# A change to a kernel

A Trainium2 kernel in raw Bass. Each change is traced through the code before it is run; then its result is given, and at the end why.

## The inputs

From the reference program:

~~~python
D_MODEL = 1024
BATCH = 1
SEQ = 1024
DEPTH = 1
N_ATTN_HEADS = 8
HEAD_DIM = 64
ATTN_WIDTH = N_ATTN_HEADS * HEAD_DIM
CONV_GROUPS = 8
CONV_WIDTH = 512
CONV_K = 3
D_FF = 4 * D_MODEL
PLE_DIM = 256
Q_BLOCK = 128
EPS = 1e-6
SPLIT_SIZES = (ATTN_WIDTH, ATTN_WIDTH, ATTN_WIDTH, CONV_WIDTH, CONV_WIDTH, CONV_WIDTH, D_MODEL, D_MODEL)
SPLIT_POINTS = tuple(int(v) for v in np.cumsum(SPLIT_SIZES)[:-1])
D_IN = sum(SPLIT_SIZES)
DEPTH_2 = 2
N_MEM = 256
BLOCK_Q = 128
MIX_WIDTH = D_MODEL
MEM_WIDTH = D_MODEL // 4
MAIN_WIDTH = MIX_WIDTH - MEM_WIDTH
MEM_HEADS = 4
MEM_DIM = MEM_WIDTH // MEM_HEADS
MLA_V = 64
MLA_HEADS = MAIN_WIDTH // MLA_V
MLA_NOPE = 64
MLA_ROPE = 32
MLA_QK = MLA_NOPE + MLA_ROPE
Q_LORA = 384
KV_LORA = 256
ROPE_THETA = 10000.0
MAX_POS_OFFSET = 4096
FOX_DIM = 64
FOX_HEADS = MAIN_WIDTH // FOX_DIM
N_A = (DEPTH_2 + 1) // 2
N_B = DEPTH_2 // 2
A_IN = Q_LORA + KV_LORA + MLA_ROPE + MEM_WIDTH + MIX_WIDTH
_drawn_inputs = setup_inputs
def setup_inputs(seed=0):
    out = dict(first_inputs(seed))
    for name, value in second_inputs(seed + 1).items():
        if name != "x":
            out[name + "_2"] = value
    return out
def setup_inputs(seed=0):
    import zlib
    import numpy as np
    out = dict(_drawn_inputs(seed))
    spreads = {}
    factors = {'g_ple': 8.0,
     'norm_pre_2': 5.145,
     'norm_post_2': 7.744,
     'mem_norm_2': 8.0,
     'q_norm_a_2': 8.0,
     'kv_norm_a_2': 8.0}
    for name, (base, spread) in spreads.items():
        noise = np.random.default_rng([zlib.crc32(name.encode()), seed]).standard_normal(out[name].shape)
        drawn = base * np.exp(spread * noise) if base else spread * noise
        out[name] = __import__('jax').numpy.asarray(drawn.astype(out[name].dtype))
    for name, factor in factors.items():
        out[name] = (out[name] * factor).astype(out[name].dtype)
    return out
~~~

## The kernel

This version passes the check below. Parts that the changes do not touch are left out, as marked.

~~~python
from contextlib import ExitStack
import numpy as np
import concourse.bass as bass
from concourse import mybir
F32 = mybir.dt.float32
F32R = mybir.dt.float32r
I32 = mybir.dt.int32
ALU = mybir.AluOpType
ACT = mybir.ActivationFunctionType
AX = mybir.AxisListType
P = 128
S = 1024
D = 1024
KT = D // P
HALF = 512
N_MEM = 256
EPS = 1e-6
SB_PAIRS = 4
# ... lines 19 to 22 left out
FOX_PAIRS = 6
MAIN_TILES = 6
# ... lines 25 to 29 left out
C_ID, C_ONE, C_TRI, C_REST = 0, 128, 256, 384
C_MASK01, C_CAP, C_NEG = 512, 768, 1024
# ... lines 32 to 34 left out
N_CONST = 1554
# ... lines 36 to 47 left out
class Tally:
    def __init__(self):
        self.counts = {}
    def now(self, what):
        return self.counts.get(what if isinstance(what, str) else id(what), 0)
    def take(self, what, k=1):
        before = self.now(what)
        self.counts[what if isinstance(what, str) else id(what)] = before + k
# ... lines 56 to 62 stand in the diff
    def sem(name):
        return ctx.enter_context(nc.semaphore(name))
    con = sb("con", [P, N_CONST], F32)
    vec = sb("vec", [P, N_VEC], F32)
    tri_r = sb("tri_r", [P, P], F32R)
    rest_r = sb("rest_r", [P, P], F32R)
    id_r = sb("id_r", [P, P], F32R)
    neg_r = sb("neg_r", [P, 2, 256], F32R)
    zero_r = sb("zero_r", [P, P], F32R)
    neg_flat = neg_r[:, :, :].rearrange("p a b -> p (a b)")
# ... lines 73 to 81 left out
    hh = sb("hh", [P, KT, S], F32R)
    hl = sb("hl", [P, KT, S], F32R)
# ... lines 84 to 87 left out
    def at(unit, name, shape, dt, extra=0):
        with ExitStack() as s:
            if unit or extra:
                s.enter_context(nc.sbuf_tensor(name + "_below", [P, unit * UNIT // 4 + extra // 4], F32))
            t = s.enter_context(nc.sbuf_tensor(name, shape, dt))
        return t
# ... lines 94 to 96 left out
    x_t = at(0, "x_t", [P, KT, S], F32)
    y_t = at(8, "y_t", [P, KT, S], F32)
# ... lines 99 to 114 stand in the diff
    cv = at(19, "cv", [P, S], F32)
    mix_t = at(16, "mix_t", [P, KT, S], F32)
# ... lines 117 to 126 left out
    km_h = [at(18 + 2 * i, f"km_h{i}", [P, 2, N_MEM], F32R) for i in range(2)]
    km_l = [at(18 + 2 * i, f"km_l{i}", [P, 2, N_MEM], F32R, 2048) for i in range(2)]
# ... lines 129 to 142 left out
    qa, ka, va = ((qa_h, qa_l), (qa2_h, qa2_l)), ((ka_h, ka_l), (ka2_h, ka2_l)), ((va_h, va_l), (va2_h, va2_l))
    trig = at(18, "trig", [P, S], F32)
# ... lines 145 to 156 stand in the diff
    ps = ctx.enter_context(nc.psum_tensor("ps", [P, 2, S], F32))
    aux = ctx.enter_context(nc.psum_tensor("aux", [P, 2, HALF], F32))
    ob = ctx.enter_context(nc.psum_tensor("ob", [P, 2, HALF], F32))
    init_in, x_in, p_in, m_in, pos_in, xold_in = map(sem, ("init_in", "x_in", "p_in", "m_in", "pos_in", "xold_in"))
    raw_in, out_in = [sem(f"raw_in{i}") for i in range(2)], [sem(f"out_in{i}") for i in range(4)]
    ot_out, spill_done, end_out = map(sem, ("ot_out", "spill_done", "end_out"))
    w_high, w_split, slab_begun, work_done = map(sem, ("w_high", "w_split", "slab_begun", "work_done"))
    work_free = [sem(f"work_free{i}") for i in range(2)]
    act_end, dve_end, act_chain, dve_chain = map(sem, ("act_end", "dve_end", "act_chain", "dve_chain"))
    const_ready = sem("const_ready")
    high_ready, tile_ready, tile_split = map(sem, ("high_ready", "tile_ready", "tile_split"))
    sq_ready, sq_used, rt_ready, diag_ready = map(sem, ("sq_ready", "sq_used", "rt_ready", "diag_ready"))
    nt_ready, nh_ready, norm_ready = map(sem, ("nt_ready", "nh_ready", "norm_ready"))
    upd_ready, final_ready = map(sem, ("upd_ready", "final_ready"))
# ... lines 171 to 176 stand in the diff
    ahead_ready, fox_ready = map(sem, ("ahead_ready", "fox_ready"))
    gate_out, gate_in = [sem(f"gate_out{i}") for i in range(2)], sem("gate_in")
    block = ctx.enter_context(nc.Block())
    def barrier(eng, t, me):
        eng.drain().then_inc(me, 1)
        n = t.next("end")
# ... lines 183 to 193 stand in the diff
        for n in range(4 * heads + 1):
            h, c = divmod(n, 4)
# ... lines 196 to 199 left out
    MEMORY = ({(1, 0): "q"}, 2)
    LATENT = ({(0, 0): "q", (0, 1): "kv", (0, 2): "vt"}, 1)
    FOX = ({(0, 0): "q", (0, 1): "k", (1, 0): "v", (1, 1): "vt"}, 2)
# ... lines 203 to 205 left out
    def _(sp):
# ... lines 207 to 242 left out
    def _(pe):
        t = Tally()
        def work():
            w = t.take("work")
            if w >= 2:
                pe.wait_ge(work_free[w % 2], w // 2)
            return w, w % 2
        def evacuated(w):
            pe.wait_ge(work_free[w % 2], w // 2 + 1)
# ... lines 252 to 256 left out
        def proj(w, sl, ks, rh, rl, n=S, ready=None):
# ... lines 258 to 269 left out
        def product(ks, rh, rl, n=S, ready=None, sl=None):
            sl = slab() if sl is None else sl
            w, slot = work()
            proj(slot, sl, ks, rh, rl, n, ready)
            return w
        def transposes(src, n):
            w, slot = work()
            for j in range(n):
                m = pe.transpose(ps[:, slot, j * P:(j + 1) * P], src[:, j * P:(j + 1) * P], ident)
            m.then_inc(work_done, 1)
            return w
        def norm_stats(ktiles, n):
# ... lines 282 to 291 left out
            m.then_inc(work_done, 1)
# ... lines 293 to 295 left out
        pe.wait_ge(init_in, 32)
# ... lines 297 to 361 stand in the diff
        for m in range(KT):
# ... lines 363 to 369 stand in the diff
        def from_split(ktiles):
            base = t.take(tile_split, ktiles)
            return lambda i: pe.wait_ge(tile_split, base + i + 1)
        ready = from_split(KT)
# ... lines 374 to 377 left out
        ready = norm_tiles(KT)
        nch = FF // FF_CHUNK
        for c in range(nch + 1):
# ... lines 381 to 384 left out
            if c > 0:
                b = t.take(tile_split, 2)
                for q in range(2):
                    sl = slab()
# ... lines 389 to 394 left out
        ready = from_split(2)
# ... lines 396 to 404 left out
        ready = norm_tiles(KT)
        for layer in range(2):
# ... lines 407 to 414 left out
        ready = norm_tiles(KT)
        def attend(heads, pieces, project, q_of, k_of, v_of, rows, keys_of, causal, bias=None):
# ... lines 417 to 482 left out
                    project(piece, following)
# ... lines 484 to 490 stand in the diff
            for m in range(KT):
                product(range(KT), hh, hl)
# ... lines 493 to 498 left out
        for _ in range(5):
# ... lines 500 to 516 left out
        for piece in ("q", "kv", "vt"):
# ... lines 518 to 523 left out
        ready = norm_tiles(KT)
        memory_attention(1, ready)
        product(range(KT), hh, hl)
        def fox_piece(piece, pair):
# ... lines 528 to 530 left out
            else:
# ... lines 532 to 538 stand in the diff
        output()
        assert t.now("slab") == TOTAL_SLABS, (t.now("slab"), TOTAL_SLABS)
    vcol = lambda c, rows=slice(0, P): vec[rows, c:c + 1]
    ccol = lambda c, rows=slice(0, P): con[rows, c:c + 1]
    LO, HI = slice(0, 64), slice(64, P)
    @block.scalar
    def _(act):
        t = Tally()
        def work():
            w = t.take("work")
            act.wait_ge(work_done, w + 1)
            return w, w % 2
        def skip(n=1):
            t.take("work", n)
        def evacuated(w):
            act.wait_ge(work_free[w % 2], w // 2 + 1)
        def chain(ins):
            ins.then_inc(act_chain, 1)
            act.wait_ge(act_chain, t.next(act_chain))
        def copy(out_, in_, scale=1.0):
            return act.activation(out_, in_, ACT.Copy, scale=scale)
        def take_out(dst, func=ACT.Copy, n=S, **kw):
            w, slot = work()
            act.activation(dst, ps[:, slot, 0:n], func, **kw).then_inc(work_free[slot], 1)
            return w
        def norm_stats(src, ktiles, n, d, ready=None):
# ... lines 565 to 572 left out
            act.activation(rt[:, 0:n // P], ps[:, slot, 0:n // P], ACT.Sqrt, bias=ccol(C_EPS), scale=1.0 / d).then_inc(rt_ready, 1)
            skip()
        def norm_tiles(ktiles, n, dst):
            for k in range(ktiles):
                act.wait_ge(nt_ready, t.next(nt_ready))
                copy(dst[:, k, :], nt[k % 2][:, 0:n]).then_inc(nh_ready, 1)
# ... lines 579 to 585 stand in the diff
        act.wait_ge(init_in, 32)
        act.wait_ge(x_in, 16 * KT)
# ... lines 588 to 635 stand in the diff
            w = t.take("work")
            evacuated(w)
            copy(c_h[:, j, :], cv[:, :]).then_inc(high_ready, 1)
# ... lines 639 to 695 left out
        for layer in range(2):
# ... lines 697 to 706 left out
        def attend(heads, pieces, project, keys_of, tile_of):
            def turned():
                g = t.take("pt")
                act.wait_ge(pt_done, g + 1)
                copy(pt_h[g % 2][:, :], aux[:, g % 2, :]).then_inc(pth_ready, 1)
            for now, before, piece, following in attention_steps(heads, pieces):
                groups = keys_of(before % 4) // 256 if before is not None else 0
                for i in range(2):
                    if i < groups:
                        turned()
                    if now is not None:
                        keys = keys_of(now % 4)
                        w = t.take("work")
                        j = (2 * now + i) % 4
                        act.wait_ge(nm_ready, t.next(nm_ready))
                        act.activation(prob[now % 2][i][:, 0:keys], ps[:, w % 2, 0:keys], ACT.Exp, bias=nm[:, j:j + 1],
                                       scale=1.0, accum_out=rsum[:, j:j + 1]).then_inc(work_free[w % 2], 1)
                for _ in range(2, groups):
                    turned()
                if before is not None:
                    h, c = divmod(before, 4)
                    rows = (LO, HI)[h % 2]
                    o = t.take("oa")
                    act.wait_ge(oa_done, o + 1)
                    if c == 0 and h % 2 == 0:
                        if t.now(ot_out) > 0:
                            act.wait_ge(ot_out, t.now(ot_out))
                    copy(ot[rows, c * 256:(c + 1) * 256], ob[0:64, o % 2, 0:256]).then_inc(oa_taken, 1)
                    if c == 3 and h % 2 == 1:
                        act.wait_ge(oa_taken, t.now("oa"))
                        act.dma_start(spill_out[tile_of(h // 2)], ot[:, :]).then_inc(ot_out, 16)
                        t.take(ot_out, 16)
# ... lines 739 to 746 stand in the diff
                    act.wait_ge(gate_out[m % 2], 16 * (m // 2))
                w = take_out(gt[m % 2][:, :], ACT.Silu)
                evacuated(w)
                act.dma_start(spill_gate[m], gt[m % 2][:, :]).then_inc(gate_out[m % 2], 16)
# ... lines 751 to 822 left out
        for piece in ("q", "kv", "vt"):
# ... lines 824 to 826 left out
        ready = updated()
# ... lines 828 to 833 left out
        w, slot = work()
        act.preload_act_table_set("natural_log_exp_and_others")
        act.activation(fx[:, :], ps[:, slot, :], ACT.Identity, bias=vcol(V_BF)).then_inc(work_free[slot], 1)
        evacuated(w)
        chain(act.activation(fe[:, :], fx[:, :], ACT.Abs))
        chain(act.activation(fe[:, :], fe[:, :], ACT.Exp, scale=-1.0))
# ... lines 840 to 846 stand in the diff
            elif piece == "v":
                take_out(fvt[:, :])
            else:
                w, slot = work()
                copy(vf[pair % 2][0][:, :, :], ps[:, slot, :].rearrange("p (k f) -> p k f", k=8)).then_inc(high_ready, 1)
        act.wait_ge(fox_ready, 1)
        for piece in ("q", "k", "v", "vt"):
# ... lines 854 to 857 left out
    def _(dve):
        t = Tally()
        def work():
            w = t.take("work")
            dve.wait_ge(work_done, w + 1)
            return w, w % 2
        def skip(n=1):
            t.take("work", n)
        def evacuated(w):
            dve.wait_ge(work_free[w % 2], w // 2 + 1)
# ... lines 868 to 870 left out
        def chain(ins):
            dve.wait_ge(dve_chain, link(ins))
        def low(dst, src, hi):
            return dve.tensor_tensor(dst, src, hi.bitcast(F32), ALU.subtract)
        def low_out(dst, hi, slot_src, slot):
            dve.wait_ge(high_ready, t.next(high_ready))
            low(dst, slot_src, hi).then_inc(work_free[slot], 1)
# ... lines 878 to 909 left out
        def update(ysrc, xsrc, dst, gain, ready=upd_ready):
            w, slot = norm_stats(KT, S)
            before = None
            for k in range(KT + 1):
                if k < KT:
                    now = link(dve.scalar_tensor_tensor(out=ysrc[:, k, :], in0=ysrc[:, k, :], scalar=vcol(gain + k),
                                                        in1=ps[:, slot, :], op0=ALU.mult, op1=ALU.mult))
                if k > 0:
                    dve.wait_ge(dve_chain, before)
                    dve.tensor_tensor(dst[:, k - 1, :], xsrc[:, k - 1, :], ysrc[:, k - 1, :], ALU.add).then_inc(ready, 1)
                before = now
            dve.drain().then_inc(work_free[slot], 1)
        def zero_pads(pads):
            for q in pads:
# ... lines 924 to 930 stand in the diff
                i = dve.scalar_tensor_tensor(out=q_low[rows, h, :], in0=ps[rows, slot, :], scalar=SCALE_64,
                                             in1=q_high[rows, h, :].bitcast(F32), op0=ALU.mult, op1=ALU.subtract)
            i.then_inc(work_free[slot], 1)
        dve.wait_ge(init_in, 32)
        for dst, c in ((tri_r, C_TRI), (rest_r, C_REST), (id_r, C_ID)):
# ... lines 936 to 1001 stand in the diff
            w2, slot = work()
            evacuated(w)
            dve.tensor_tensor(cu[:, 2:2 + S], ps[:, slot, :], cc[:, :], ALU.mult).then_inc(work_free[slot], 1)
# ... lines 1005 to 1068 left out
        for layer in range(2):
# ... lines 1070 to 1079 left out
        def attend(heads, pieces, project, keys_of, forget=False):
# ... lines 1081 to 1101 left out
            for now, before, piece, following in attention_steps(heads, pieces):
# ... lines 1103 to 1114 left out
                    if i + 2 < groups:
                        turned()
# ... lines 1117 to 1124 stand in the diff
            if not gates_here:
                dve.wait_ge(gate_in, 16)
# ... lines 1127 to 1140 left out
        def rope(slot, dst):
            chain(dve.tensor_tensor(dst[64:96, :], ps[64:96, slot, :], trig[64:96, :], ALU.mult))
# ... lines 1143 to 1149 stand in the diff
        a0, a1, a2 = (a[HI, :] for a in ang)
        chain(dve.tensor_copy(a0, posi[HI, :]))
# ... lines 1152 to 1157 left out
        c1 = 6.28125
# ... lines 1159 to 1167 left out
        w, slot = work()
# ... lines 1169 to 1192 left out
        for piece in ("q", "kv", "vt"):
            latent_piece(piece, 0)
        attend(MLA_HEADS, LATENT, latent_piece, lambda c: (c + 1) * 256)
# ... lines 1196 to 1202 stand in the diff
        dve.wait_ge(ln_ready, t.next(ln_ready))
        chain(dve.scalar_tensor_tensor(out=fe[:, :], in0=fx[:, :], scalar=0.0, in1=fe[:, :], op0=ALU.min, op1=ALU.subtract))
        chain(dve.tensor_tensor_scan(out=fx[:, :], data0=fone[:, :], data1=fe[:, :], initial=0.0, op0=ALU.mult, op1=ALU.add))
        chain(dve.tensor_copy(b_all[:, :], fx[:, :]))
        chain(dve.tensor_copy(a_base[0:32, :], b_all[0:32, :].bitcast(F32)))
# ... lines 1208 to 1220 stand in the diff
            elif piece == "v":
                skip()
# ... lines 1223 to 1226 left out
        for piece in ("q", "k", "v", "vt"):
# ... lines 1228 to 1236 left out
    for at, a, b in cols:
# ... lines 1238 to 1243 left out
    for pair in range(SB_PAIRS):
# ... lines 1245 to 1261 left out
    for layer in range(2):
# ... lines 1263 to 1274 left out
    for pair in range(FOX_PAIRS):
# ... lines 1276 to 1281 left out
    for at, g in gains:
# ... lines 1283 to 1291 left out
    before = i[:, None] < i[None, :]
# ... lines 1293 to 1311 left out
def kernel(**inputs):
# ... lines 1313 to 1328 left out
    }
# ... lines 1330 to 1335 stand in the diff
    program(nc, *args)
    r = run_bass_kernel_spmd(nc, [arrays], core_ids=[0])
    return np.ascontiguousarray(r.results[0]["out_t"].T)[None]
~~~

## The check

Each version is built for the chip and then run in the instruction-level simulator with its race detector on. The run must end, and the outputs must be finite and agree with the reference within bounds. A version can fail by a data race, a semaphore race, a deadlock, NaN or inf, wrong values, a read of memory that it has not written, or a refusal by the build. The simulator fills memory that was never written with NaN and refuses most reads of bytes that still belong to an earlier tile.

## Change 1, to the kernel above

~~~diff
--- before.py
+++ after.py
@@ -56,7 +56,7 @@
         return before
     def next(self, what, k=1):
         return self.take(what, k) + k
-def program(nc, wall, vecs, consts, xt, pt, memt, pos, spill_x, spill_out, spill_gate, out):
+def program(nc, wall, vecs, consts, xt, pt, memt, pos, spill_x, spill_o, spill_out, spill_gate, out):
     ctx = ExitStack()
     def sb(name, shape, dt):
         return ctx.enter_context(nc.sbuf_tensor(name, shape, dt))
@@ -99,16 +99,20 @@
     sq = [at(22 + i, f"sq{i}", [P, S], F32) for i in range(2)]
     nt = [at(24 + i, f"nt{i}", [P, S], F32) for i in range(2)]
     acc = at(26, "acc", [P, S], F32)
-    o_h, o_l = at(0, "o_h", [P, 4, S], F32R), at(4, "o_l", [P, 4, S], F32R)
-    qp_h, qp_l = at(8, "qp_h", [P, 2, S], F32R), at(10, "qp_l", [P, 2, S], F32R)
-    k_h, k_l = at(12, "k_h", [P, S], F32R), at(13, "k_l", [P, S], F32R)
-    vp_h, vp_l = at(14, "vp_h", [P, 2, 8, P], F32R), at(16, "vp_l", [P, 2, 8, P], F32R)
-    zb = [at(18 + i, f"zb{i}", [P, 2, HALF], F32) for i in range(2)]
-    eb = at(20, "eb", [P, 2, HALF], F32)
-    vt = at(20, "vt", [P, S], F32)
-    sp_h = [at(21 + i, f"sp_h{i}", [P, 2, HALF], F32R) for i in range(2)]
-    sp_l = [at(23 + i, f"sp_l{i}", [P, 2, HALF], F32R) for i in range(2)]
-    pw_h, pw_l = at(25, "pw_h", [P, 2, HALF], F32R), at(26, "pw_l", [P, 2, HALF], F32R)
+    pads = [(at(8 + 4 * i, f"qp_h{i}", [P, 2, S], F32R), at(10 + 4 * i, f"qp_l{i}", [P, 2, S], F32R)) for i in range(2)]
+    ks = [(at(2 + 2 * i, f"k_h{i}", [P, S], F32R), at(3 + 2 * i, f"k_l{i}", [P, S], F32R)) for i in range(2)]
+    vs = [(at(u, f"v_h{u}", [P, 8, P], F32R), at(u + 1, f"v_l{u}", [P, 8, P], F32R)) for u in (6, 16)]
+    vts = [at(u, f"vt{u}", [P, S], F32) for u in (6, 16)]
+    op = at(0, "op", [P, 2, S], F32R)
+    op_h, op_l = op[:, 0, :], op[:, 1, :]
+    zb = [at(18 + i, f"zb{i}", [P, 2, HALF], F32) for i in range(3)]
+    pw_l = [at(18 + i, f"pw_l{i}", [P, 2, HALF], F32R) for i in range(3)]
+    eb = [at(21 + i, f"eb{i}", [P, 2, HALF], F32) for i in range(3)]
+    sp_l = [at(21 + i, f"sp_l{i}", [P, 2, HALF], F32R) for i in range(3)]
+    sp_h = [at(24 + i, f"sp_h{i}", [P, 2, HALF], F32R) for i in range(2)]
+    pw_h = at(26, "pw_h", [P, 2, HALF], F32R)
+    o_all = at(0, "o_all", [P, 2, 4, S], F32R)
+    o_h, o_l = o_all[:, 0, :, :], o_all[:, 1, :, :]
     c_h, c_l = at(8, "c_h", [P, 4, S], F32R), at(12, "c_l", [P, 4, S], F32R)
     cc = at(16, "cc", [P, S], F32)
     cu = at(17, "cu", [P, 2 + S], F32)
@@ -145,12 +149,11 @@
     qf = at(19, "qf", [P, S], F32)
     ang = [at(22 + i, f"ang{i}", [P, S], F32) for i in range(3)]
     posi = at(25, "posi", [P, S], I32)
-    qf_pad = ((qp_h, qp_l), (at(12, "qp2_h", [P, 2, S], F32R), at(14, "qp2_l", [P, 2, S], F32R)))
     kf = [(at(4 + 2 * i, f"kf_h{i}", [P, S], F32R), at(5 + 2 * i, f"kf_l{i}", [P, S], F32R)) for i in range(2)]
     vf = [(at(18 + 2 * i, f"vf_h{i}", [P, 8, P], F32R), at(19 + 2 * i, f"vf_l{i}", [P, 8, P], F32R)) for i in range(2)]
     fvt = at(0, "fvt", [P, S], F32)
     a_base, a_head, b_all = at(1, "a_base", [P, S], F32), at(2, "a_head", [P, S], F32R), at(3, "b_all", [P, S], F32R)
-    fx, fe, fone = at(12, "fx", [P, S], F32), at(13, "fe", [P, S], F32), at(14, "fone", [P, S], F32)
+    fx, fe, fone = at(4, "fx", [P, S], F32), at(5, "fe", [P, S], F32), at(6, "fone", [P, S], F32)
     y_h, y_l = at(0, "y_h", [P, KT, S], F32R), at(8, "y_l", [P, KT, S], F32R)
     gt = [at(16 + i, f"gt{i}", [P, S], F32) for i in range(2)]
     go = [at(22 + i, f"go{i}", [P, S], F32) for i in range(4)]
@@ -171,6 +174,8 @@
     ln_ready, sp_ready, sph_ready, spl_ready = map(sem, ("ln_ready", "sp_ready", "sph_ready", "spl_ready"))
     tri_done, d_ready, pwh_ready, pwl_ready = map(sem, ("tri_done", "d_ready", "pwh_ready", "pwl_ready"))
     av_done, oh_ready, o_ready = map(sem, ("av_done", "oh_ready", "o_ready"))
+    abs_ready, ea_ready, pw_ready, rest_done = map(sem, ("abs_ready", "ea_ready", "pw_ready", "rest_done"))
+    op_left, o_in = map(sem, ("op_left", "o_in"))
     nm_ready, p_ready, pn_ready, pt_done = map(sem, ("nm_ready", "p_ready", "pn_ready", "pt_done"))
     pth_ready, ptl_ready, oa_done, oa_taken = map(sem, ("pth_ready", "ptl_ready", "oa_done", "oa_taken"))
     table_ready, sin_ready, qn_ready, rope_ready = map(sem, ("table_ready", "sin_ready", "qn_ready", "rope_ready"))
@@ -183,11 +188,32 @@
         eng.wait_ge(act_end, n)
         eng.wait_ge(dve_end, n)
     SB_UNITS = []
-    for chunk in range(2):
-        for kb in range(4 * chunk + 3, -1, -1):
-            first = min(max(kb * P - chunk * HALF, 0), HALF - 256)
-            SB_UNITS.append((chunk, kb, first, HALF - first))
+    for pair in range(SB_PAIRS):
+        for chunk in range(2):
+            for kb in range(4 * chunk + 3, -1, -1):
+                first = min(max(kb * P - chunk * HALF, 0), HALF - 256)
+                SB_UNITS.append((pair, chunk, kb, first, HALF - first))
     NU = len(SB_UNITS)
+    SB_PIECES = {2: "q", 4: "k", 6: "v", 8: "vt"}
+    def sb_piece(step):
+        if 0 <= step < NU:
+            pair, u = divmod(step, NU // SB_PAIRS)
+            if u in SB_PIECES and pair + 1 < SB_PAIRS:
+                return SB_PIECES[u], pair + 1
+        return None, None
+    def sb_works(t):
+        w, z_work, piece_work = t.now("work"), {0: t.now("work")}, {}
+        for step in range(NU + 3):
+            if step + 1 < NU:
+                w += 1
+                z_work[step + 1] = w
+            if sb_piece(step)[0]:
+                w += 1
+                piece_work[step] = w
+        z_work["end"] = w + 1
+        return z_work, piece_work
+    def first_of_chunk(u):
+        return SB_UNITS[u][2] == 4 * SB_UNITS[u][1] + 3
     def attention_steps(heads, pieces):
         table, group = pieces
         steps = []
@@ -297,65 +323,75 @@
         norm_stats(KT, S)
         ready = norm_tiles(KT)
         pe.wait_ge(const_ready, 1)
-        for pair in range(SB_PAIRS):
-            for _ in range(2):
-                product(range(KT), hh, hl, ready=ready)
-                ready = None
-            w = product(range(KT), hh, hl)
-            evacuated(w)
-            w = transposes(vt, 8)
-            evacuated(w)
-            def z_unit(u):
-                chunk, kb, first, n = SB_UNITS[u]
-                w, slot = work()
-                for h in range(2):
-                    for j, (l, r) in enumerate(((k_h, qp_h), (k_l, qp_h), (k_h, qp_l))):
-                        q0 = chunk * HALF + first
-                        m = pe.matmul(ps[:, slot, h * HALF:h * HALF + n], l[:, kb * P:(kb + 1) * P],
-                                      r[:, h, q0:q0 + n], start=(j == 0), stop=(j == 2))
-                m.then_inc(work_done, 1)
-            def suffix(u, tri):
-                chunk, kb, first, n = SB_UNITS[u]
-                for h in range(2):
-                    for r in (sp_h[u % 2], sp_l[u % 2]):
-                        m = pe.matmul(aux[:, h, first:first + n], tri[:, :], r[:, h, 0:n],
-                                      start=False, stop=True, skip_group_check=True)
-                return m
-            def clear_sums():
-                for h in range(2):
-                    pe.matmul(aux[:, h, :], zero_r[:, :], neg_flat, start=True, stop=True, skip_group_check=True)
-            def av(u):
-                chunk, kb, first, n = SB_UNITS[u]
-                pe.wait_ge(pwl_ready, t.next(pwl_ready))
-                o = t.o_chunk % 2
-                if kb == 4 * chunk + 3:
-                    if t.o_chunk >= 2:
-                        pe.wait_ge(o_ready, t.o_chunk - 1)
-                    pe.matmul(ob[:, o, :], zero_r[:, :], neg_flat, start=True, stop=True, skip_group_check=True)
-                for h in range(2):
-                    for l, r in ((vp_h, pw_h), (vp_l, pw_h), (vp_h, pw_l)):
-                        m = pe.matmul(ob[:, o, first:first + n], l[:, h, kb, :], r[:, h, 0:n],
-                                      start=False, stop=True, skip_group_check=True)
-                m.then_inc(av_done, 1)
-                if kb == 0:
-                    t.o_chunk += 1
-            if pair == 0:
-                t.o_chunk = 0
-            z_unit(0)
-            for u in range(NU + 1):
-                if u + 1 < NU:
-                    z_unit(u + 1)
-                if u > 0:
-                    pe.wait_ge(d_ready, t.next(d_ready))
-                if u < NU:
-                    if SB_UNITS[u][1] == 4 * SB_UNITS[u][0] + 3:
-                        clear_sums()
-                    else:
-                        suffix(u - 1, rest_r)
-                    pe.wait_ge(spl_ready, t.next(spl_ready))
-                    suffix(u, tri_r).then_inc(tri_done, 1)
-                if u > 0:
-                    av(u - 1)
+        made = {}
+        def sb_project(piece, pair):
+            if piece == "vt":
+                evacuated(made["v", pair])
+                made[piece, pair] = transposes(vts[pair % 2], 8)
+            else:
+                made[piece, pair] = product(range(KT), hh, hl, ready=ready if (piece, pair) == ("q", 0) else None)
+        def logits(u):
+            pair, chunk, kb, first, n = SB_UNITS[u]
+            if u % (NU // SB_PAIRS) == 0:
+                evacuated(made["q", pair])
+                evacuated(made["k", pair])
+            w, slot = work()
+            k, q = ks[pair % 2], pads[pair % 2]
+            for h in range(2):
+                for j, (a, b) in enumerate(((0, 0), (1, 0), (0, 1))):
+                    q0 = chunk * HALF + first
+                    m = pe.matmul(ps[:, slot, h * HALF:h * HALF + n], k[a][:, kb * P:(kb + 1) * P],
+                                  q[b][:, h, q0:q0 + n], start=(j == 0), stop=(j == 2))
+            m.then_inc(work_done, 1)
+        def suffix(u, tri):
+            first, n = SB_UNITS[u][3:]
+            for h in range(2):
+                for r in (sp_h[u % 2], sp_l[u % 3]):
+                    m = pe.matmul(aux[:, h, first:first + n], tri[:, :], r[:, h, 0:n],
+                                  start=False, stop=True, skip_group_check=True)
+            return m
+        def clear(banks):
+            for h in range(2):
+                m = pe.matmul(banks[:, h, :], zero_r[:, :], neg_flat, start=True, stop=True, skip_group_check=True)
+            return m
+        def av(u):
+            pair, chunk, kb, first, n = SB_UNITS[u]
+            pe.wait_ge(pwl_ready, u + 1)
+            if first_of_chunk(u):
+                if t.now("chunks") > 0:
+                    pe.wait_ge(o_ready, t.now("chunks"))
+                t.take("chunks")
+                if chunk == 0:
+                    evacuated(made["vt", pair])
+                clear(ob)
+            v = vs[pair % 2]
+            for h in range(2):
+                for a, r in ((0, pw_h), (1, pw_h), (0, pw_l[u % 3])):
+                    m = pe.matmul(ob[0:64, h, first:first + n], v[a][:, kb, h * 64:(h + 1) * 64], r[:, h, 0:n],
+                                  start=False, stop=True, skip_group_check=True)
+            m.then_inc(av_done, 1)
+        for piece in ("q", "k", "v", "vt"):
+            sb_project(piece, 0)
+        logits(0)
+        clear(aux)
+        for step in range(NU + 3):
+            if step >= 3:
+                av(step - 3)
+            if step + 1 < NU:
+                logits(step + 1)
+            if 2 <= step < NU + 1:
+                u = step - 2
+                pe.wait_ge(d_ready, u + 1)
+                if first_of_chunk(u + 1):
+                    clear(aux).then_inc(rest_done, 1)
+                else:
+                    suffix(u, rest_r).then_inc(rest_done, 1)
+            if 1 <= step <= NU:
+                pe.wait_ge(spl_ready, step)
+                suffix(step - 1, tri_r).then_inc(tri_done, 1)
+            piece, pair = sb_piece(step)
+            if piece:
+                sb_project(piece, pair)
         for j in range(CONV_TILES):
             for _ in range(3):
                 product(range(KT), hh, hl)
@@ -363,7 +399,7 @@
             product(range(KT), hh, hl)
             product(range(KT), hh, hl)
             sl = slab()
-            product(range(4), o_h, o_l, sl=sl, ready=(lambda i: pe.wait_ge(o_ready, 2 * SB_PAIRS)) if m == 0 else None)
+            product(range(4), o_h, o_l, sl=sl, ready=(lambda i: pe.wait_ge(o_in, 32)) if m == 0 else None)
             product(range(4, 8), c_h, c_l, sl=sl,
                     ready=(lambda i: pe.wait_ge(tile_split, CONV_TILES)) if m == 0 else None)
         t.take(tile_split, CONV_TILES)
@@ -484,7 +520,7 @@
         def memory_attention(layer, ready):
             product(range(KT), hh, hl, ready=ready)
             attend(4, MEMORY, lambda piece, pair: product(range(KT), hh, hl),
-                   lambda h: [q[:, h % 2, :] for q in qf_pad[h // 2]], lambda h: (km_h[layer][:, h // 2, :], km_l[layer][:, h // 2, :]),
+                   lambda h: [q[:, h % 2, :] for q in pads[h // 2]], lambda h: (km_h[layer][:, h // 2, :], km_l[layer][:, h // 2, :]),
                    lambda h, kb: (vm_h[layer][:, kb, h * 64:h * 64 + 64], vm_l[layer][:, kb, h * 64:h * 64 + 64]),
                    P, lambda c: N_MEM, False)
         def gates():
@@ -532,7 +568,7 @@
                 state[piece] = product(range(KT), hh, hl)
         for piece in ("q", "k", "v", "vt"):
             fox_piece(piece, 0)
-        attend(2 * FOX_PAIRS, FOX, fox_piece, lambda h: [q[:, h % 2, :] for q in qf_pad[h // 2 % 2]], lambda h: kf[h // 2 % 2],
+        attend(2 * FOX_PAIRS, FOX, fox_piece, lambda h: [q[:, h % 2, :] for q in pads[h // 2 % 2]], lambda h: kf[h // 2 % 2],
                lambda h, kb: [v[:, kb, h % 2 * 64:h % 2 * 64 + 64] for v in vf[h // 2 % 2]],
                P, lambda c: (c + 1) * 256, True, (a_head, b_all))
         gates()
@@ -579,7 +615,7 @@
         def updated():
             base = t.take(upd_ready, KT)
             return lambda i: act.wait_ge(upd_ready, base + i + 1)
-        def q_pair(q=qp_h):
+        def q_pair(q):
             w, slot = work()
             copy(q[LO, 0, :], ps[LO, slot, :], SCALE_64)
             copy(q[HI, 1, :], ps[HI, slot, :], SCALE_64).then_inc(high_ready, 1)
@@ -588,48 +624,74 @@
         norm_stats(x_t, KT, S, D)
         norm_tiles(KT, S, hh)
         act.preload_act_table_set("natural_log_exp_and_others")
-        for pair in range(SB_PAIRS):
-            q_pair()
-            w, slot = work()
-            copy(k_h[:, :], ps[:, slot, :]).then_inc(high_ready, 1)
-            take_out(vt[:, :])
-            w, slot = work()
-            tiles = ps[:, slot, :].rearrange("p (k f) -> p k f", k=8)
-            copy(vp_h[:, 0, :, 0:64], tiles[:, :, 0:64])
-            copy(vp_h[:, 1, :, 64:P], tiles[:, :, 64:P]).then_inc(high_ready, 1)
-            d_base, spl_base, av_base = t.take(d_ready, NU), t.take(spl_ready, NU), t.take(av_done, NU)
-            for u in range(NU + 2):
-                if u < NU:
-                    n = SB_UNITS[u][3]
-                    w = t.take("work")
-                    evacuated(w)
-                    if spl_base + u > 0:
-                        act.wait_ge(spl_ready, spl_base + u)
-                    z, e = zb[u % 2][:, :, 0:n], eb[:, :, 0:n]
-                    chain(act.activation(e, z, ACT.Abs))
-                    chain(act.activation(e, e, ACT.Exp, scale=-1.0))
-                if 0 < u <= NU:
-                    nb = SB_UNITS[u - 1][3]
-                    zp = zb[(u - 1) % 2][:, :, 0:nb]
-                    act.wait_ge(d_ready, d_base + u)
-                    act.activation(zp, zp, ACT.Exp).then_inc(act_chain, 1)
-                    exp_done = t.next(act_chain)
-                if u < NU:
-                    act.activation(e, e, ACT.Ln, bias=ccol(C_ONE), scale=1.0).then_inc(ln_ready, 1)
-                if 0 < u <= NU:
-                    act.wait_ge(act_chain, exp_done)
-                    if av_base + u > 1:
-                        act.wait_ge(av_done, av_base + u - 1)
-                    copy(pw_h[:, :, 0:nb], zp).then_inc(pwh_ready, 1)
-                if u < NU:
-                    act.wait_ge(sp_ready, t.next(sp_ready))
-                    copy(sp_h[u % 2][:, :, 0:n], e).then_inc(sph_ready, 1)
-                if u >= 2 and SB_UNITS[u - 2][1] == 0:
-                    o = t.take("o_chunk")
-                    if av_base + u > 1:
-                        act.wait_ge(av_done, av_base + u - 1)
-                    c = SB_UNITS[u - 2][0]
-                    copy(o_h[:, pair, c * HALF:(c + 1) * HALF], ob[:, o % 2, :]).then_inc(oh_ready, 1)
+        def sb_take(piece, pair):
+            if piece == "q":
+                q_pair(pads[pair % 2][0])
+            elif piece == "k":
+                w, slot = work()
+                copy(ks[pair % 2][0][:, :], ps[:, slot, :]).then_inc(high_ready, 1)
+            elif piece == "v":
+                take_out(vts[pair % 2][:, :])
+            else:
+                w, slot = work()
+                copy(vs[pair % 2][0][:, :, :], ps[:, slot, :].rearrange("p (k f) -> p k f", k=8)).then_inc(high_ready, 1)
+        for piece in ("q", "k", "v", "vt"):
+            sb_take(piece, 0)
+        z_work, piece_work = sb_works(t)
+        for step in range(NU + 4):
+            a, m, b = step, step - 1, step - 2
+            if a < NU:
+                n = SB_UNITS[a][4]
+                w = z_work[a]
+                act.wait_ge(work_done, w + 1)
+                if a >= 3:
+                    act.wait_ge(rest_done, a - 2)
+                e = eb[a % 3][:, :, 0:n]
+                zsrc = ps[:, w % 2, :].rearrange("p (h q) -> p h q", h=2)
+                act.activation(e, zsrc[:, :, 0:n], ACT.Abs).then_inc(abs_ready, 1)
+            if 0 <= b < NU:
+                zb_n = zb[b % 3][:, :, 0:SB_UNITS[b][4]]
+                act.wait_ge(d_ready, b + 1)
+                act.activation(zb_n, zb_n, ACT.Exp).then_inc(pw_ready, 1)
+            if a < NU:
+                act.wait_ge(abs_ready, a + 1)
+                act.activation(e, e, ACT.Exp, scale=-1.0).then_inc(ea_ready, 1)
+            if 0 <= m < NU:
+                nm_ = SB_UNITS[m][4]
+                act.wait_ge(sp_ready, m + 1)
+                if m >= 2:
+                    act.wait_ge(rest_done, m - 1)
+                copy(sp_h[m % 2][:, :, 0:nm_], eb[m % 3][:, :, 0:nm_]).then_inc(sph_ready, 1)
+            if 0 <= b < NU:
+                act.wait_ge(pw_ready, b + 1)
+                if b >= 1:
+                    act.wait_ge(av_done, b)
+                copy(pw_h[:, :, 0:SB_UNITS[b][4]], zb_n).then_inc(pwh_ready, 1)
+            if a < NU:
+                act.wait_ge(ea_ready, a + 1)
+                act.activation(e, e, ACT.Ln, bias=ccol(C_ONE), scale=1.0).then_inc(ln_ready, 1)
+            done = step - 3
+            if 0 <= done < NU and SB_UNITS[done][2] == 0:
+                pair, chunk = SB_UNITS[done][0:2]
+                act.wait_ge(av_done, done + 1)
+                if chunk == 0 and pair > 0:
+                    act.wait_ge(op_left, 16 * pair)
+                cols = slice(chunk * HALF, (chunk + 1) * HALF)
+                copy(op_h[LO, cols], ob[0:64, 0, :])
+                copy(op_h[HI, cols], ob[0:64, 1, :]).then_inc(oh_ready, 1)
+            sent = step - 4
+            if 0 <= sent < NU and SB_UNITS[sent][1:3] == (1, 0):
+                pair = SB_UNITS[sent][0]
+                act.wait_ge(o_ready, 2 * pair + 2)
+                act.dma_start(spill_o[pair], op[:, :, :].bitcast(F32)).then_inc(op_left, 16)
+            piece, pair = sb_piece(step - 1)
+            if piece:
+                t.take("work", piece_work[step - 1] - t.now("work"))
+                sb_take(piece, pair)
+        t.take("work", z_work["end"] - t.now("work"))
+        act.wait_ge(op_left, 16 * SB_PAIRS)
+        for part in range(2):
+            act.dma_start(o_all[:, part, :, :].bitcast(F32), spill_o[:, :, part, :].rearrange("k p s -> p k s")).then_inc(o_in, 16)
         for j in range(CONV_TILES):
             take_out(cc[:, :])
             skip()
@@ -739,8 +801,8 @@
                 if piece:
                     project(piece, following)
         def memory_attention():
-            q_pair(qf_pad[0][0])
-            attend(4, MEMORY, lambda piece, pair: q_pair(qf_pad[pair][0]), lambda c: N_MEM, lambda pair: MAIN_TILES + pair)
+            q_pair(pads[0][0])
+            attend(4, MEMORY, lambda piece, pair: q_pair(pads[pair][0]), lambda c: N_MEM, lambda pair: MAIN_TILES + pair)
         def gates_to_dram():
             for m in range(KT):
                 if m >= 2:
@@ -840,7 +902,7 @@
         act.activation(fe[:, :], fe[:, :], ACT.Ln, bias=ccol(C_ONE), scale=1.0).then_inc(ln_ready, 1)
         def fox_piece(piece, pair):
             if piece == "q":
-                q_pair(qf_pad[pair % 2][0])
+                q_pair(pads[pair % 2][0])
             elif piece == "k":
                 w, slot = work()
                 copy(kf[pair % 2][0][:, :], ps[:, slot, :]).then_inc(high_ready, 1)
@@ -924,7 +986,7 @@
                 dve.memset(q[HI, 0, :].bitcast(F32), 0.0)
                 i = dve.memset(q[LO, 1, :].bitcast(F32), 0.0)
             return i
-        def q_pair(q_high=qp_h, q_low=qp_l):
+        def q_pair(q_high, q_low):
             w, slot = work()
             dve.wait_ge(high_ready, t.next(high_ready))
             for h, rows in ((0, LO), (1, HI)):
@@ -936,66 +998,77 @@
             dve.tensor_copy(dst[:, :], con[:, c:c + P])
         dve.tensor_copy(neg_flat, con[:, C_NEG:C_NEG + 512])
         dve.memset(zero_r[:, :].bitcast(F32), 0.0)
-        dve.memset(vp_h[:, 0, :, 64:P].bitcast(F32), 0.0)
-        dve.memset(vp_h[:, 1, :, 0:64].bitcast(F32), 0.0)
-        dve.memset(vp_l[:, 0, :, 64:P].bitcast(F32), 0.0)
-        dve.memset(vp_l[:, 1, :, 0:64].bitcast(F32), 0.0)
-        zero_pads((qp_h, qp_l)).then_inc(const_ready, 1)
+        zero_pads(pads[0] + pads[1]).then_inc(const_ready, 1)
         dve.wait_ge(x_in, 16 * KT)
         norm(x_t, KT, S, V_PRE, hh, hl)
-        for pair in range(SB_PAIRS):
-            q_pair()
-            w, slot = work()
-            low_out(k_l[:, :], k_h[:, :], ps[:, slot, :], slot)
-            skip()
-            w, slot = work()
-            dve.wait_ge(high_ready, t.next(high_ready))
-            tiles = ps[:, slot, :].rearrange("p (k f) -> p k f", k=8)
-            dve.tensor_tensor(vp_l[:, 0, :, 0:64], tiles[:, :, 0:64], vp_h[:, 0, :, 0:64].bitcast(F32), ALU.subtract)
-            low(vp_l[:, 1, :, 64:P], tiles[:, :, 64:P], vp_h[:, 1, :, 64:P]).then_inc(work_free[slot], 1)
-            pwl_base = t.take(pwl_ready, NU)
-            for u in range(NU + 2):
-                if 0 < u <= NU:
-                    chunk, kb, first, nb = SB_UNITS[u - 1]
-                    z = zb[(u - 1) % 2]
-                    dve.wait_ge(tri_done, t.next(tri_done))
-                    d = dve.tensor_tensor(z[:, :, 0:nb], z[:, :, 0:nb], aux[:, :, first:first + nb], ALU.subtract)
-                    if kb >= 4 * chunk:
-                        chain(d)
-                        a, b = (0, 256) if kb == 4 * chunk + 3 else (0, P)
-                        for h in range(2):
-                            d = dve.tensor_tensor(z[:, h, a:b], z[:, h, a:b], con[:, C_CAP + 256 - b:C_CAP + 256], ALU.min)
-                    d.then_inc(d_ready, 1)
-                if u < NU:
-                    chunk, kb, first, n = SB_UNITS[u]
-                    w, slot = work()
-                    z, e = zb[u % 2], eb
-                    if pwl_base + u > 1:
-                        dve.wait_ge(pwl_ready, pwl_base + u - 1)
-                    zsrc = ps[:, slot, :].rearrange("p (h q) -> p h q", h=2)
-                    dve.tensor_copy(z[:, :, 0:n], zsrc[:, :, 0:n]).then_inc(work_free[slot], 1)
-                    evacuated(w)
-                    dve.wait_ge(ln_ready, t.next(ln_ready))
-                    i = dve.scalar_tensor_tensor(out=e[:, :, 0:n], in0=z[:, :, 0:n], scalar=0.0, in1=e[:, :, 0:n],
-                                                 op0=ALU.max, op1=ALU.add)
-                    if kb >= 4 * chunk:
-                        chain(i)
-                        b = 256 if kb == 4 * chunk + 3 else P
-                        for h in range(2):
-                            i = dve.tensor_tensor(e[:, h, 0:b], e[:, h, 0:b], con[:, C_MASK01 + 256 - b:C_MASK01 + 256], ALU.mult)
-                    i.then_inc(sp_ready, 1)
-                if 0 < u <= NU:
-                    dve.wait_ge(pwh_ready, t.next(pwh_ready))
-                    low(pw_l[:, :, 0:nb], zb[(u - 1) % 2][:, :, 0:nb], pw_h[:, :, 0:nb]).then_inc(pwl_ready, 1)
-                if u < NU:
-                    dve.wait_ge(sph_ready, t.next(sph_ready))
-                    low(sp_l[u % 2][:, :, 0:n], e[:, :, 0:n], sp_h[u % 2][:, :, 0:n]).then_inc(spl_ready, 1)
-                if u >= 2 and SB_UNITS[u - 2][1] == 0:
-                    o = t.take("o_chunk")
-                    c = SB_UNITS[u - 2][0]
-                    dve.wait_ge(oh_ready, t.next(oh_ready))
-                    cols = slice(c * HALF, (c + 1) * HALF)
-                    low(o_l[:, pair, cols], ob[:, o % 2, :], o_h[:, pair, cols]).then_inc(o_ready, 1)
+        def sb_take(piece, pair):
+            if piece == "q":
+                q_pair(*pads[pair % 2])
+            elif piece == "k":
+                w, slot = work()
+                low_out(ks[pair % 2][1][:, :], ks[pair % 2][0][:, :], ps[:, slot, :], slot)
+            elif piece == "v":
+                skip()
+            else:
+                w, slot = work()
+                low_out(vs[pair % 2][1][:, :, :], vs[pair % 2][0][:, :, :],
+                        ps[:, slot, :].rearrange("p (k f) -> p k f", k=8), slot)
+        for piece in ("q", "k", "v", "vt"):
+            sb_take(piece, 0)
+        z_work, piece_work = sb_works(t)
+        for step in range(NU + 4):
+            a, m, b = step, step - 1, step - 2
+            if 0 <= b < NU:
+                pair, chunk, kb, first, n = SB_UNITS[b]
+                z = zb[b % 3]
+                dve.wait_ge(tri_done, b + 1)
+                d = dve.tensor_tensor(z[:, :, 0:n], z[:, :, 0:n], aux[:, :, first:first + n], ALU.subtract)
+                if kb >= 4 * chunk:
+                    chain(d)
+                    c0, c1 = (0, 256) if kb == 4 * chunk + 3 else (0, P)
+                    cap = con[:, C_CAP + 256 - c1:C_CAP + 256].unsqueeze(1).broadcast_to([P, 2, c1])
+                    d = dve.tensor_tensor(z[:, :, c0:c1], z[:, :, c0:c1], cap, ALU.min)
+                d.then_inc(d_ready, 1)
+            if 0 <= m < NU:
+                pair, chunk, kb, first, n = SB_UNITS[m]
+                z, e = zb[m % 3], eb[m % 3]
+                evacuated(z_work[m])
+                dve.wait_ge(ln_ready, m + 1)
+                i = dve.scalar_tensor_tensor(out=e[:, :, 0:n], in0=z[:, :, 0:n], scalar=0.0, in1=e[:, :, 0:n],
+                                             op0=ALU.max, op1=ALU.add)
+                if kb >= 4 * chunk:
+                    chain(i)
+                    c1 = 256 if kb == 4 * chunk + 3 else P
+                    mask = con[:, C_MASK01 + 256 - c1:C_MASK01 + 256].unsqueeze(1).broadcast_to([P, 2, c1])
+                    i = dve.tensor_tensor(e[:, :, 0:c1], e[:, :, 0:c1], mask, ALU.mult)
+                i.then_inc(sp_ready, 1)
+            if a < NU:
+                n, w = SB_UNITS[a][4], z_work[a]
+                dve.wait_ge(abs_ready, a + 1)
+                if a >= 3:
+                    dve.wait_ge(av_done, a - 2)
+                zsrc = ps[:, w % 2, :].rearrange("p (h q) -> p h q", h=2)
+                dve.tensor_copy(zb[a % 3][:, :, 0:n], zsrc[:, :, 0:n]).then_inc(work_free[w % 2], 1)
+            if 0 <= m < NU:
+                n = SB_UNITS[m][4]
+                dve.wait_ge(sph_ready, m + 1)
+                low(sp_l[m % 3][:, :, 0:n], eb[m % 3][:, :, 0:n], sp_h[m % 2][:, :, 0:n]).then_inc(spl_ready, 1)
+            if 0 <= b < NU:
+                n = SB_UNITS[b][4]
+                dve.wait_ge(pwh_ready, b + 1)
+                low(pw_l[b % 3][:, :, 0:n], zb[b % 3][:, :, 0:n], pw_h[:, :, 0:n]).then_inc(pwl_ready, 1)
+            done = step - 3
+            if 0 <= done < NU and SB_UNITS[done][2] == 0:
+                chunk = SB_UNITS[done][1]
+                dve.wait_ge(oh_ready, t.next(oh_ready))
+                cols = slice(chunk * HALF, (chunk + 1) * HALF)
+                low(op_l[LO, cols], ob[0:64, 0, :], op_h[LO, cols])
+                low(op_l[HI, cols], ob[0:64, 1, :], op_h[HI, cols]).then_inc(o_ready, 1)
+            piece, pair = sb_piece(step - 1)
+            if piece:
+                t.take("work", piece_work[step - 1] - t.now("work"))
+                sb_take(piece, pair)
+        t.take("work", z_work["end"] - t.now("work"))
         chain(dve.memset(cu[:, 0:2], 0.0))
         for j in range(CONV_TILES):
             w = t.take("work")
@@ -1117,8 +1190,8 @@
                 if piece:
                     project(piece, following)
         def memory_attention():
-            q_pair(*qf_pad[0])
-            attend(4, MEMORY, lambda piece, pair: q_pair(*qf_pad[pair]), lambda c: N_MEM)
+            q_pair(*pads[0])
+            attend(4, MEMORY, lambda piece, pair: q_pair(*pads[pair]), lambda c: N_MEM)
         def gates_and_output(gain, ready, gates_here):
             barrier(dve, t, dve_end)
             n_out = t.take("out_use", KT) // 4
@@ -1143,7 +1216,7 @@
             chain(dve.tensor_tensor(ps[64:96, slot, :], ps[96:P, slot, :], trig[96:P, :], ALU.mult))
             return dve.tensor_tensor(dst[64:96, :], ps[64:96, slot, :], dst[64:96, :], ALU.add)
         barrier(dve, t, dve_end)
-        zero_pads(qf_pad[0] + qf_pad[1])
+        zero_pads(pads[0] + pads[1])
         memory_attention()
         barrier(dve, t, dve_end)
         dve.wait_ge(pos_in, 16)
@@ -1196,7 +1269,7 @@
         gates_and_output(V_POST2, upd_ready, False)
         norm(x_t, KT, S, V_PRE2 + 8, hh, hl)
         barrier(dve, t, dve_end)
-        zero_pads(qf_pad[0] + qf_pad[1])
+        zero_pads(pads[0] + pads[1])
         memory_attention()
         w = t.take("work")
         chain(dve.memset(fone[:, :], 1.0))
@@ -1208,13 +1281,10 @@
         chain(dve.tensor_tensor(a_base[32:64, :], fx[32:64, :], b_all[32:64, :].bitcast(F32), ALU.subtract))
         chain(dve.memset(a_base[HI, :], -1.0))
         chain(dve.tensor_tensor(b_all[96:P, :], fx[96:P, :], b_all[96:P, :].bitcast(F32), ALU.subtract))
-        dve.memset(b_all[LO, :].bitcast(F32), 1.0)
-        chain(dve.memset(qf_pad[1][0][HI, 0, :].bitcast(F32), 0.0))
-        chain(dve.memset(qf_pad[1][0][LO, 1, :].bitcast(F32), 0.0))
-        dve.memset(qf_pad[1][1][HI, 0, :].bitcast(F32), 0.0).then_inc(fox_ready, 1)
+        dve.memset(b_all[LO, :].bitcast(F32), 1.0).then_inc(fox_ready, 1)
         def fox_piece(piece, pair):
             if piece == "q":
-                q_pair(*qf_pad[pair % 2])
+                q_pair(*pads[pair % 2])
             elif piece == "k":
                 w, slot = work()
                 low_out(kf[pair % 2][1][:, :], kf[pair % 2][0][:, :], ps[:, slot, :], slot)
@@ -1330,6 +1400,7 @@
     nc = bacc.Bacc("TRN2", target_bir_lowering=False, num_devices=1)
     args = [nc.dram_tensor(n, v.shape, mybir.dt.from_np(v.dtype), kind="ExternalInput").ap() for n, v in arrays.items()]
     args.append(nc.dram_tensor("spill_x", [P, KT, S], F32).ap())
+    args.append(nc.dram_tensor("spill_o", [SB_PAIRS, P, 2, S], F32).ap())
     args.append(nc.dram_tensor("spill_out", [KT, P, S], F32).ap())
     args.append(nc.dram_tensor("spill_gate", [KT, P, S], F32).ap())
     args.append(nc.dram_tensor("out_t", [D, S], F32, kind="ExternalOutput").ap())
~~~

### Trace

1. The hunks in order.
- Signature gains `spill_o`.
- Stick-breaking buffers are re-placed: `pads` 8–15, `ks` 2–5, `vs`/`vts` at 6 and 16, `op` 0–1, `zb`/`pw_l` 18–20, `eb`/`sp_l` 21–23, `sp_h` 24–25, `pw_h` 26, `o_all` 0–7.
- `qf_pad` becomes `pads`; `fx, fe, fone` move from 12–14 to 4–6.
- Six semaphores are added.
- `SB_UNITS` spans four pairs; `sb_piece`, `sb_works` and `first_of_chunk` are new.
- The PE loop becomes one pipeline over aux, ob and ps. Its mix product waits `o_in`.
- ACT and DVE loops are rewritten to match, with a spill and reload of the head outputs.
- Pad names change in the later attentions. Fox loses the re-zeroing of `pads[1]`. `spill_o` is allocated as [4, P, 2, S].

2. Work numbers. NU = 4·(4+8) = 48, with 12 units per pair. With base w0, PE takes `logits(0)` as w0, then at each step `logits(step+1)`, then a piece. At step 2 that gives z3 = w0+3 and piece q1 = w0+4; at step 3, z4 = w0+5. `sb_works` counts in that order, and "end" is the last index plus one. The `t.take("work", piece_work[step-1] - t.now("work"))` lines never go negative. No mismatch.

3. Can the slots deadlock? A piece of step s shares its slot with z[s], which DVE frees in step s. z[s+3], issued at PE step s+2, needs that piece freed, done at the end of ACT or DVE step s+1. DVE step s+1 needs z[s+1] (PE step s), `tri_done` s (PE step s), and `av_done` s-1, which is the opening of PE step s+1. None of these needs PE step s+2.

4. A middle trip, step 10. PE: `av(7)` waits `pwl_ready` 8 (DVE step 9); `d_ready` 9 comes from DVE step 10, which needs `tri_done` 9 (PE step 9); `spl_ready` 10 is m = 9 of DVE step 10. That DVE step first needs `ln_ready` 10 (ACT step 9), `abs_ready` 11 (z10, PE step 9) and `av_done` 8, just issued. ACT step 10 needs `rest_done` 8 for both a = 10 and m = 9. `rest_done` 8 is u = 7, PE step 9. The cycle stays open. At the last trip `rest_done` reaches 47, while the largest waits are 45 (a = 47) and 46 (m = 47); `av(47)` is at PE step 50, inside `range(NU + 3)`.

5. Is a ring buffer overwritten early? `eb[a % 3]` is rewritten after `rest_done >= a-2`, that is, unit a-3 finished both tri and rest. Where a chunk ends, `clear(aux)` carries the count and tri is already behind it on PE; matmuls complete in program order, as the Trainium skill's TensorE page states. `sp_h[m % 2]` waits `rest_done` m-1, unit m-2. `zb[a % 3]`, whose bytes become `pw_l`, waits `av_done` a-2. The single `pw_h` waits `av_done` b. All four counts fit.

6. Same-engine reads after writes. DVE copies z at step a; `evacuated(z_work[m])` precedes its use at the next step. ACT has `abs_ready`, `ea_ready` and `pw_ready` between Abs, Exp, Ln and the `pw_h` copy. The masked operations use `chain`. The in-place `low` into `sp_l` follows `sph_ready`, and that into `pw_l` follows `pwh_ready`. The missing-wait hazard the Trainium skill's VectorE page warns of does not arise.

7. PSUM banks. ACT reads ps for Abs and DVE only copies after `abs_ready`; PE reuses the slot after DVE's `work_free`. aux is read between `tri_done` and `d_ready`, and PE waits `d_ready` before both `rest_r` and `clear(aux)`. ob is now one buffer: `first_of_chunk` waits `o_ready` for the chunk count. For unit 4, PE step 7 waits `o_ready` 1; DVE gives it in step 6 after `oh_ready`, and ACT step 6 needs `av_done` 4, issued at the opening of PE step 6. `clear(ob)` sets the bits on every column, so the `start=False` sums onto `ob[0:64]` add onto zero.

8. Operands. `low(op_l[HI, cols], ob[0:64, 1, :], op_h[HI, cols])` takes a PSUM input at partition 0 and an SBUF input at 64. The quadrant rule on the VectorE page is about two SBUF inputs; this has one, and one PSUM input. ACT already moves `ob[0:64]` to HI rows for `ot`. Broadcasting `cap` and `mask` repeats an input only. Fine.

9. Shared units. `vts[i]` and the high half of `vs[i]` are the same unit: transposes read it, `work_done` follows, then ACT overwrites it. Pair 2 writes unit 6 at ACT step 21 (piece v, u = 6, step 30 for pair 3, 18 for pair 2).

10. Correction to step 9: sb_piece(18) projects v for pair 2 and ACT takes it at step 19. `av(11)`, the last of pair 0, is PE step 14, before that product on the same queue. `ks[0]` is rewritten at ACT step 17, `logits(11)` being PE step 10. `pads[0]` is rewritten at ACT step 15. All are ordered by `work_done`. Pair 0's writes over `x_t` follow products that needed every normalized tile.

11. The spill. ACT step u+4 waits `o_ready` 2·pair+2, sends `op`, and the next pair's first copy waits `op_left` 16·pair; DVE's writes follow through `oh_ready`. The last is sent = 47 at step 51, within `range(NU + 4)`. Then `op_left` 64 precedes the reloads, and `av_done` 48 was seen, so `ks` and `vs[0]` are dead. `[P, 4, S]` matches `spill_o[:, :, part, :]` rearranged. Two DMAs add 32 to `o_in`, and PE waits for the full 32. The bytes carry already-rounded values. Every quarter of `op` is written before it is sent.

12. After the loop: cc and cu (16, 17) overlay `vs[1]`. DVE's memset of cu follows its last `oh_ready`, hence `av_done` 48; ACT's cc follows a later product. `c_h`/`c_l` over the pads follow likewise.

13. Zeros. `const_ready` now follows `zero_pads(pads[0] + pads[1])`, and `q_pair` writes only the two diagonal quarters. In fox, both pads are zeroed before `memory_attention`, and with `fx, fe, fone` moved away nothing printed soils `pads[1]`, so the removed memsets are not missed.

14. Do `fx, fe, fone` at 4–6 meet kf at 4–7? ACT's `act.wait_ge(fox_ready, 1)` stands before its k copies, and DVE's incrementing memset comes after chained reads of fx. Do they meet `x_t` (0–7), which must be saved before fox? The memset of `fone` comes right after `memory_attention()`, earlier than the old first write into 0–7, `b_all`. The lines that wait on the spill of x are left out, so this order cannot be confirmed. Nothing printed shows a fault there.

15. Weighing. The new pipeline's counts, reuse distances and bank hand-overs all hold. The riskiest new access is the `o_all` reload over `ks`, `vs[0]` and `op`, closed by `act.wait_ge(op_left, 16 * SB_PAIRS)` behind `av_done` 48 and `o_ready` 8. What remains open is `fone` over x's units, resting on unseen waits. The forecast is a pass.

Verdict before the run: it passes the check (chance of passing: 73 in 100).

### Result

The version read memory that it had not written, or went out of bounds.

~~~text
RuntimeError: Attempt to read data for sbuf tensor fx (id: 239) accessed memory that's potentially conflicting with
  - x_t (line 92, 
~~~

## Trying a fix

The message says that a read of `fx` (id 239) met bytes still held by `x_t`; it is cut after "line 92", the allocation in `at`. ACT's later reads of `fx` follow its own write. DVE's do not: the new DVE loop waits `dve.wait_ge(ln_ready, m + 1)` and never tallies, so fox's `t.next(ln_ready)` is 1, while the loop already raised `ln_ready` to 48. DVE reads `fx` before ACT writes it, on unit 4 of `x_t`. A repair must make that wait 49, ACT's fox Ln. `t.take(ln_ready, NU)` after the loop also keeps any other tallied use right. No other semaphore of that loop shows a later tallied wait in print. The `fone` memset, now on unit 6, likewise precedes ACT's signal and moves behind the wait.

~~~diff
--- before.py
+++ after.py
@@ -1070,4 +1070,5 @@
                 sb_take(piece, pair)
         t.take("work", z_work["end"] - t.now("work"))
+        t.take(ln_ready, NU)
         chain(dve.memset(cu[:, 0:2], 0.0))
         for j in range(CONV_TILES):
@@ -1273,6 +1274,6 @@
         memory_attention()
         w = t.take("work")
+        dve.wait_ge(ln_ready, t.next(ln_ready))
         chain(dve.memset(fone[:, :], 1.0))
-        dve.wait_ge(ln_ready, t.next(ln_ready))
         chain(dve.scalar_tensor_tensor(out=fe[:, :], in0=fx[:, :], scalar=0.0, in1=fe[:, :], op0=ALU.min, op1=ALU.subtract))
         chain(dve.tensor_tensor_scan(out=fx[:, :], data0=fone[:, :], data1=fe[:, :], initial=0.0, op0=ALU.mult, op1=ALU.add))
~~~

NU is 48, so the fox wait becomes 49, which only ACT's last Ln supplies; `fx` and `fe` are then both written. ACT needs nothing from the moved memset before that Ln, so no cycle arises, and `fone` is still written before the scan. The open risk is ACT's own write of `fx` and `fe` over units 4 and 5: its order behind the spill of x likely rests on left-out lines. A hidden race there is possible but less likely than a pass. Chance of passing: 82 in 100.

The patched version passed the check.

The run confirms that restoring the 48 to the tally cures the fault; no chip ran it. It did not test the `fone` move alone, and whether that move is needed rests on left-out lines. The cause's "No other semaphore of that loop" is too wide: `high_ready` and `work_done` also have later tallied waits, but their tallies stay in step.

## Why change 1 failed

The rule is the code's own: a relative count has to include every earlier increment. Before the change, each unit's `t.next(ln_ready)` in the DVE loop kept the tally in step through all four pairs. A chip would be harmed too (not run): the Trainium skill's overview page says that engines run in parallel and synchronize only through semaphores, so DVE could compute the forget sums from old bytes.

The trace in hindsight. Step 14 reached the place and missed it. It asked who else uses units 4 to 7 and noted "DVE's incrementing memset comes after chained reads of fx", but never asked whether `fx` had been written before those reads. Its closing claim that nothing printed shows a fault there is therefore false.

Step 4 checked `ln_ready` only inside the new loop, and step 6 did not name it. The removed `t.next(ln_ready)`, the added `m + 1` and the surviving fox wait are all printed. A search for each semaphore switched to absolute counts would have shown `ln_ready` used again.

Step 15 left another risk open, `fone` over the units of `x_t`. It was wrong to name that as all that remained open, since the fox wait on `ln_ready` was already satisfied by the new loop, and its forecast of a pass was wrong with it. The patched version keeps `fone` at unit 6 but moves its memset behind the wait, so its run does not settle whether the earlier memset was safe. The counts in steps 2 to 5 hold for the new loops. Step 9 ties ACT step 21 to piece v of pair 2, which is wrong: ACT takes that piece at step 19, as step 10 corrects, and ACT step 21 writes unit 6 again for piece vt.

To carry over. When a loop's waits change from a running tally to absolute counts, list every later wait on the same semaphore that still uses the tally, and compute its number against the increments already made.
